# A change to a kernel

A Trainium2 kernel in Tile. Each change is traced through the code before it is run; then its result is given, and at the end why.

## The inputs

From the reference program:

~~~python
D_MODEL = 1024
BATCH = 1
SEQ = 512
DEPTH = 2
MLA_HEADS = 8
MLA_NOPE = 64
MLA_ROPE = 32
MLA_V = 64
Q_LORA = 384
KV_LORA = 256
MLA_WIDTH = MLA_HEADS * MLA_V
DIL_PAIRS = ((128, 1), (512, 4), (2048, 16))
DIL_GROUPS = 3
DIL_HEADS = 8
DIL_HD = 64
DIL_WIDTH = DIL_HEADS * DIL_HD
ROT_DIM = DIL_HD // 4
MIX_WIDTH = MLA_WIDTH + DIL_WIDTH
ROPE_THETA = 500000.0
Q_BLOCK = 128
EPS = 1e-6
IN_SPLITS = (Q_LORA, KV_LORA, MLA_ROPE, MLA_WIDTH, 3 * DIL_GROUPS * DIL_WIDTH, DIL_WIDTH)
IN_WIDTH = Q_LORA + KV_LORA + MLA_ROPE + MLA_WIDTH + 3 * DIL_GROUPS * DIL_WIDTH + DIL_WIDTH
GRID_W = 64
CTX_LEN = 256
N_Q_HEADS = 8
N_KV_HEADS = 2
HEAD_DIM = 64
Q_PER_KV = N_Q_HEADS // N_KV_HEADS
ATTN_WIDTH = N_Q_HEADS * HEAD_DIM
KV_WIDTH = N_KV_HEADS * HEAD_DIM
ROPE_THETA_2 = 10000.0
POOL_WINDOWS = (2, 4, 8, 16)
POOL_GROUP = 128
POOL_WIDTH = POOL_GROUP * len(POOL_WINDOWS)
SG_GROUPS = 4
SG_GROUP_WIDTH = 128
SG_CHUNK = 128
SG_WIDTH = SG_GROUPS * SG_GROUP_WIDTH
CONV_K = 3
def setup_inputs(seed=0):
    out = dict(first_inputs(seed))
    for name, value in second_inputs(seed + 1).items():
        if name != "x":
            out[name + "_2"] = value
    return out
def setup_inputs(seed=0):
    import zlib
    import numpy as np
    out = dict(_drawn_inputs(seed))
    spreads = {}
    factors = {'norm_g': 8.0,
     'q_norm_g': 8.0,
     'kv_norm_g': 8.0,
     'ctx_2': 5.451,
     'q_gain_2': 8.0,
     'k_gain_2': 8.0,
     'sg_gain_2': 4.651,
     'router_g_b_2': 20.897,
     'router_e_b_2': 22.484,
     'sg_b_2': 3.356}
    for name, (base, spread) in spreads.items():
        noise = np.random.default_rng([zlib.crc32(name.encode()), seed]).standard_normal(out[name].shape)
        drawn = base * np.exp(spread * noise) if base else spread * noise
        out[name] = __import__('jax').numpy.asarray(drawn.astype(out[name].dtype))
    for name, factor in factors.items():
        out[name] = (out[name] * factor).astype(out[name].dtype)
    return out
~~~

## The kernel

This version passes the check below. Parts that the changes do not touch are left out, as marked.

~~~python
from itertools import chain, islice, repeat, zip_longest
import ml_dtypes
import numpy as np
import concourse.bass as bass
import concourse.tile as tile
from concourse import mybir
F32 = mybir.dt.float32
F32R = mybir.dt.float32r
BF16 = mybir.dt.bfloat16
I32 = mybir.dt.int32
U32 = mybir.dt.uint32
AF = mybir.ActivationFunctionType
# ... lines 13 to 18 left out
P = 128
# ... lines 20 to 38 left out
def layout(inp):
# ... lines 40 to 46 left out
    for L in range(2):
        wk = _kp(w[L])
        wc.append(_cat([wk[:, :, 0:336], wk[:, :, 336:672]]))
        vs = []
        for half in range(2):
            for g in range(3):
                c0 = 1184 + ((g * 3 + 2) * 8 + 4 * half) * 64
                vs.append(wk[:, :, c0 : c0 + 256])
        wv.append(_cat(vs))
        qs = []
        for hp in range(4):
            for t, g in QK_ORDER:
                qs.append(wk[:, :, _dil_cols(g, t, hp)])
        wqk.append(_cat(qs))
        gs = []
        for c0 in (672, 5792):
            for hp in range(4):
                gs.append(wk[:, :, c0 + hp * P : c0 + (hp + 1) * P])
        wg.append(_cat(gs))
# ... lines 66 to 68 left out
        for half in range(2):
            cols = [h * 96 + 64 + half * 16 + j for h in range(8) for j in range(16)]
            ms.append(uq[:, :, cols])
        for half in range(2):
            cols = [h * 128 + 64 + d for h in range(4 * half, 4 * half + 4) for d in range(64)]
            ms.append(ukv[:, :, cols])
        for hp in range(4):
            cols = [h * 96 + d for h in (2 * hp, 2 * hp + 1) for d in range(64)]
            ms.append(uq[:, :, cols])
            cols = [h * 128 + d for h in (2 * hp, 2 * hp + 1) for d in range(64)]
            ms.append(ukv[:, :, cols])
        wm.append(_cat(ms))
        ok = _kp(f["w_out"][L])
        os_ = []
        for grp in range(4):
            for n in range(2):
                os_.append(ok[:, 2 * grp : 2 * grp + 2, n * 512 : (n + 1) * 512])
        wo.append(_cat(os_))
# ... lines 87 to 124 left out
    for key in ("even_w_out_2", "odd_w_out_2"):
        ok = _kp(f[key][0])
        mo.append(_cat([
# ... lines 128 to 137 left out
    for L in range(2):
        for e in range(16):
            gk, uk, dk = _kp(f["w_gate_2"][L, e]), _kp(f["w_up_2"][L, e]), _kp(f["w_down_2"][L, e])
            gu = np.concatenate([gk, uk], axis=2)
            me.append(_cat([gu, dk[:, :, 0:512], dk[:, :, 512:1024]]))
# ... lines 143 to 146 left out
def constants():
# ... lines 148 to 191 left out
    for w in (2, 4, 8, 16):
        ic.append(w / (np.clip(tt + w - w // 2, 0, S) - np.clip(tt - w // 2, 0, S)))
# ... lines 194 to 208 left out
class Phase:
# ... lines 210 to 219 left out
    def __exit__(self, *a):
# ... lines 221 to 223 left out
        for tags in self.groups:
            for tag in tags:
                k.of.pop(tag, None)
# ... lines 227 to 230 left out
class K:
    def __init__(self, tc, ins, sb, ps, dr):
        self.tc, self.nc, self.I, self.sb, self.ps, self.dr = tc, tc.nc, ins, sb, ps, dr
# ... lines 234 to 238 left out
        self.of = {}
# ... lines 240 to 246 left out
    def t(self, shape, tag, bufs, dt=F32):
        pool = self.sb if tag in ("wraw", "whi", "wlo", "cath", "catl") else self.two if tag == "big" else self.of.get(tag, self.pool)
        if TAGS is not None:
            n = int(np.prod(shape[1:])) * (2 if dt == BF16 else 4)
            key = (pool.name, tag)
            TAGS[key] = max(TAGS.get(key, 0), n * bufs)
        return pool.tile(shape, dt, tag=tag, bufs=bufs, name=self.nm(tag))
# ... lines 254 to 273 left out
    def bank(self, tag, dt=F32):
        bufs = {"mm": 3, "s": 2, "pt": 2, "av": 1}[tag]
        return self.ps.tile([P, 512], dt, tag=tag, bufs=bufs, name=self.nm("ps" + tag))
    def raw(self, src, off, n):
        raw = self.t([P, n], "wraw", 4)
        self.nc.sync.dma_start(raw, src[:, off : off + n])
        return raw
    def weights(self, src, off, n, gate=None, raw=None, sub=None, tag=None):
        nc = self.nc
        if raw is None:
            raw = self.raw(src, off, n)
        if gate is not None:
            m = gate.shape[-1]
            r3 = raw.rearrange("p (a b) -> p a b", b=m)
            nc.gpsimd.tensor_tensor(r3, r3, gate.unsqueeze(1).to_broadcast([P, n // m, m]), ALU.mult)
        hi = self.t([P, n], *(tag or ("whi", 3)), F32R)
        lo = self.t([P, n], *(tag or ("wlo", 3)), F32R)
        self.split_to(hi, lo, raw, sub)
        if self.extra is not None:
            for _ in range(self.rate):
                next(self.extra, None)
        return hi, lo
    def mm3(self, out, lhs, rhs, first, last):
        mm = self.nc.tensor.matmul
        mm(out, lhs[0], rhs[0], start=first, stop=False)
        mm(out, lhs[0], rhs[1], start=False, stop=False)
        mm(out, lhs[1], rhs[0], start=False, stop=last)
    def fm(self, w, nk, rhs):
        acc = self.bank("mm")
        for c in range(nk):
            wc = (w[0][:, c * P : (c + 1) * P], w[1][:, c * P : (c + 1) * P])
            self.mm3(acc, wc, rhs[c], c == 0, c == nk - 1)
        return acc
    def copy(self, out, in_):
        self.flip ^= 1
        if self.flip:
            self.nc.scalar.activation(out, in_, AF.Copy)
        else:
            self.nc.vector.tensor_copy(out, in_)
    def rsqrt(self, ss, n, eps=True):
        out = []
        run(self.rsqrt_steps(ss, n, out.append, eps))
# ... lines 316 to 339 left out
    def split_to(self, hi, lo, src, sub=None):
        self.nc.scalar.activation(hi, src, AF.Copy)
        (sub or self.nc.vector).tensor_tensor(lo, src, hi.bitcast(F32), ALU.subtract)
    def transpose_norm(self, xn, hT, i):
        run(self.norm_steps(xn, hT, i))
    def norm_steps(self, xn, hT, i):
        nc = self.nc
        for q in range(2):
            pt = self.bank("pt")
            for j in range(4):
                k = 4 * q + j
                nc.tensor.transpose(pt[:, j * P : (j + 1) * P], xn[:, k * P : (k + 1) * P], self.ident)
            src = pt.rearrange("p (k t) -> p k t", k=4)
            c0 = i * P
            ks = slice(4 * q, 4 * q + 4)
            self.split_to(hT[0][:, ks, c0 : c0 + P], hT[1][:, ks, c0 : c0 + P], src)
# ... lines 356 to 366 left out
def weave(units, fill):
    total, done, j = sum(c for c, _ in fill), 0.0, 0
    for u, unit in enumerate(units):
# ... lines 370 to 374 left out
def block1_layer(k, L, x, hT):
    nc, I, t, fm = k.nc, k.I, k.t, k.fm
# ... lines 377 to 384 left out
    def wc_weights(half):
        return [
            k.weights(I["wc"][L], half * 2688 + k0_ * 336, nk * 336, raw=raws[k0_ // 3] if half == 0 else None,
                      tag=("v4", 10) if half == 0 and k0_ < 6 else None, sub=nc.gpsimd if L and half == 0 else None)
            for k0_, nk in chunks
        ]
    def latents(half, i):
        acc = k.bank("mm")
        for c in range(8):
            w = wc[half][c // 3]
            o = (c % 3) * 336
            k.mm3(acc[:, 0:336], tok(c, slice(i * P, (i + 1) * P)),
                  (w[0][:, o : o + 336], w[1][:, o : o + 336]), c == 0, c == 7)
        dst = cts[i][:, half * 336 : (half + 1) * 336]
        if L and half == 0:
            nc.scalar.activation(dst, acc[:, 0:336], AF.Copy)
# ... lines 401 to 412 left out
    def normal(i, xn):
# ... lines 414 to 416 left out
        elif not L:
            wc.append(wc_weights(0))
    if L:
# ... lines 420 to 426 left out
        def turned(i):
            nc.scalar.activation(us[i], us[i], AF.Copy, scale=rss[i])
            return k.norm_steps(us[i], hT, i)
        with k.tc.manual_schedule(engines={ENG.PE, ENG.SP, ENG.Pool, ENG.Activation, ENG.DVE}):
# ... lines 431 to 448 left out
            wc.append(wc_weights(1))
# ... lines 450 to 457 left out
    def qk(hp):
        out = qks[hp] = {}
        tiles = []
        R = []
        def block(b):
            if b % 4 == 0:
                R.append(t([P, 512], "rope", 3))
            tt, g = QK_ORDER[b]
            acc = fm(k.weights(I["wqk"][L], (hp * 6 + b) * 1024, 1024), 8, hfm)
            if (tt, g) == (1, 0):
# ... lines 468 to 471 left out
                nc.scalar.activation(body, acc, AF.Copy)
            else:
                dst = body = t([P, 512], "qk", 10)
                nc.scalar.activation(
                    dst.rearrange("p (r l) -> p r l", r=4),
                    acc.rearrange("p (l r) -> p r l", r=4),
                    AF.Copy,
# ... lines 479 to 481 left out
            tiles.append(body)
# ... lines 483 to 485 left out
        def rope():
            dil_cs = t([P, 2, 512], "v4", 10)
            nc.sync.dma_start(dil_cs, I["dil_cs"])
            for j in range(2):
# ... lines 490 to 495 left out
                else:
                    for sl, perm in ((slice(0, 32), "p (r l) -> p r l"), (slice(32, 64), "p (r l) -> p l r")):
# ... lines 498 to 504 left out
    def vproj(half):
        vs = vss[half] = {}
        ws = {}
        def tile(g, i):
            if i == 0:
                base = (half * 3 + g) * 2048
                ws[g] = [k.weights(I["wv"][L], base + c * 1024, 1024) for c in range(2)]
                vs[g] = t([P, 4, 256], "v4", 10)
            acc = k.bank("mm")
            sl = slice(i, 512, 4) if g else slice(i * P, (i + 1) * P)
            for c in range(8):
                w, o = ws[g][c // 4], (c % 4) * 256
                k.mm3(acc[:, 0:256], tok(c, sl), (w[0][:, o : o + 256], w[1][:, o : o + 256]), c == 0, c == 7)
            if g:
                nc.scalar.activation(vs[g][:, i, :], acc[:, 0:256], AF.Copy, scale=0.5)
            else:
                for src, dst in ((0, 64), (64, 0)):
                    nc.scalar.activation(vs[g][dst : dst + 64, (i + (src > 0)) % 4, :], acc[src : src + 64, 0:256], AF.Copy, scale=0.5)
        return [(2.6, lambda g=g, i=i: tile(g, i)) for g in (1, 2, 0) for i in range(4)]
    def gate(which, hp):
        def step():
            acc = fm(k.weights(I["wg"][L], (which * 4 + hp) * 1024, 1024), 8, hfm)
# ... lines 527 to 530 left out
    def wout(grp, ws=None):
        ws = ws or []
        def halves(i):
            if not ws:
                ws.extend(k.weights(I["wo"][L], grp * 2048 + n * 1024, 1024) for n in range(2))
            cat = cats[grp]
            for n in range(2):
                acc = k.bank("mm")
                for b in range(2):
                    cs = slice(i * P, (i + 1) * P)
                    w = ws[n]
                    k.mm3(acc, (cat[0][:, b, cs], cat[1][:, b, cs]),
# ... lines 543 to 547 left out
    def proj(hp):
        w = []
        def query():
            w.append(k.weights(I["wm"][L], 1792 + hp * 640, 640, tag=None if hp else ("k0", 2)))
            qa = fm(w[0], 3, cT[0:3])
            for e in range(2):
                h = 2 * hp + e
                q = t([96, 512], "qk", 10)
                nc.scalar.activation(q[0:64, :], qa[e * 64 : e * 64 + 64, :], AF.Copy, scale=-MLA_SCALE)
# ... lines 557 to 559 left out
        def key():
            ka = fm((w[0][0][:, 384:640], w[0][1][:, 384:640]), 2, cT[3:5])
            for e in range(2):
# ... lines 563 to 565 left out
                mq[2 * hp + e].append(kt)
# ... lines 567 to 573 left out
    if len(wc) < 2:
        wc.append(wc_weights(1))
# ... lines 576 to 591 left out
    def latent(b):
        pt = k.bank("pt")
        for i in range(4):
            nc.tensor.transpose(pt[:, i * P : (i + 1) * P], cts[i][:, b * P : (b + 1) * P], ident)
        c_ = t([P, 2, 512], "v4", 10, F32R)
        nc.scalar.activation(c_[:, 0, :], pt, AF.Copy, scale=gs[:, b : b + 1])
        nc.vector.scalar_tensor_tensor(c_[:, 1, :], pt, gs[:, b : b + 1], c_[:, 0, :].bitcast(F32), op0=ALU.mult, op1=ALU.subtract)
        cT.append((c_[:, 0, :], c_[:, 1, :]))
# ... lines 600 to 616 left out
    pt = k.bank("pt")
    for i in range(4):
        nc.tensor.transpose(pt[0:32, i * P : (i + 1) * P], ko[:, i, :], ident)
    krT = t([32, 512], "krT", 1)
    k.copy(krT, pt[0:32, :])
    w1 = k.weights(I["wm"][L], 0, 768)
    w2 = k.weights(I["wm"][L], 768, 1024)
    qx = []
    for b in range(2):
        qx.append(fm((w1[0][:, b * 384 : (b + 1) * 384], w1[1][:, b * 384 : (b + 1) * 384]), 3, cT[0:3]))
# ... lines 627 to 637 left out
    for half in range(2):
        v = t([P, 4, 256], "v4", 10)
        for i in range(4):
            acc = k.bank("mm")
            for c in range(2):
                o = half * 512 + c * 256
                ct = cT[3 + c]
                k.mm3(acc[:, 0:256], (ct[0][:, i * P : (i + 1) * P], ct[1][:, i * P : (i + 1) * P]),
                      (w2[0][:, o : o + 256], w2[1][:, o : o + 256]), c == 0, c == 1)
            nc.scalar.activation(v[:, i, :], acc[:, 0:256], AF.Copy, scale=0.5)
        vm.append(v)
# ... lines 649 to 657 left out
    def scores(u):
# ... lines 659 to 662 left out
        rows = slice(e * 64, e * 64 + 64)
# ... lines 664 to 667 left out
        cs = slice(i * P, (i + 1) * P)
        if not dil:
            q, kt = mq[hh]
            nc.tensor.matmul(sp, q[:, cs], kt, start=True, stop=True)
# ... lines 672 to 674 left out
        else:
# ... lines 676 to 685 left out
            nc.tensor.matmul(sp[:, 256:384], q1[rows, cs], k1[rows, cs], start=True, stop=True)
            nc.tensor.matmul(sp[:, 384:512], q2[rows, cs], k2[rows, cs], start=True, stop=True)
# ... lines 688 to 691 left out
    def transposed(u):
        h, i = u // 4, u % 4
        hd = heads[h]
        pt = k.bank("pt")
        for j in range(4):
            nc.tensor.transpose(pt[:, j * P : (j + 1) * P], hd.pr[i][:, j * P : (j + 1) * P], ident)
# ... lines 698 to 701 left out
        k.copy(dst, pt.rearrange("p (j q) -> p j q", j=4))
    def values(h):
        dil, hh = h // 8, h % 8
        e, hp = hh % 2, hh // 2
        rows = slice(e * 64, e * 64 + 64)
# ... lines 707 to 732 left out
        if e == 1:
# ... lines 734 to 743 left out
            k.split_to(cat[0][:, hp % 2, :], cat[1][:, hp % 2, :], sg)
# ... lines 745 to 766 left out
    for w, fill in enumerate(fills):
# ... lines 768 to 770 left out
    if L:
        k.kvw = [k.weights(I["ew"], c * 1024, 1024) for c in range(2)]
    w3 = wout(3, [k.weights(I["wo"][L], 6144 + n * 1024, 1024, tag=("v4", 10) if n else None) for n in range(2)])
# ... lines 774 to 781 left out
def adaln(k, rows):
    nc, I, t = k.nc, k.I, k.t
# ... lines 784 to 792 left out
    for L in range(2):
# ... lines 794 to 802 left out
        for j in (*range(16, 48), *range(16)):
            if L == 0 and j == 0:
                sC = cond("c_ctx")
            w = t([P, D], "wraw", 4)
# ... lines 807 to 842 left out
def wout2(k, src, grp, cat, x, g1B):
    ws = [k.weights(src, (grp * 2 + n) * 1024, 1024, gate=g1B[:, n * 512 : (n + 1) * 512]) for n in range(2)]
    def tiles():
        for i in range(4):
            for n in range(2):
                acc = k.bank("mm")
                for b in range(2):
                    cs = slice(i * P, (i + 1) * P)
                    w = ws[n]
                    k.mm3(acc, (cat[0][:, b, cs], cat[1][:, b, cs]),
# ... lines 853 to 857 left out
def token_acc(k, ws, lhs, nk, acc=None, c0=None):
    acc = k.bank("mm") if acc is None else acc
    for c in range(nk) if c0 is None else range(c0, c0 + 4):
        w = ws[c // 4]
        o = (c % 4) * 256
        k.mm3(acc[:, 0:256], lhs(c), (w[0][:, o : o + 256], w[1][:, o : o + 256]), c == 0, c == nk - 1)
    return acc
def tokmajor(k, ws, lhs, nk, dst):
    k.copy(dst, token_acc(k, ws, lhs, nk)[:, 0:256])
def hparts(hT):
    fmv = [(hT[0][:, c, :], hT[1][:, c, :]) for c in range(8)]
    def tok(i):
        sl = slice(i * P, (i + 1) * P)
        return lambda c: (hT[0][:, c, sl], hT[1][:, c, sl])
    return fmv, tok
def ctx_steps(k):
    nc, I, t = k.nc, k.I, k.t
# ... lines 875 to 887 left out
    def project(i):
# ... lines 889 to 892 left out
        acc = token_acc(k, k.kvw, lambda c: (aT[i][0][:, c, :], aT[i][1][:, c, :]), 8)
        nc.scalar.activation(T[:, i, :], acc[:, 0:256], AF.Copy)
# ... lines 895 to 901 left out
    def scale():
        T, rs = Tc["t"], []
        yield from k.rsqrt_steps(Tc["ss"], 4, rs.append)
# ... lines 905 to 908 left out
    def keys():
        T = Tc["t"]
        pt = k.bank("pt")
        for i in range(2):
            nc.tensor.transpose(pt[:, i * P : (i + 1) * P], T[:, i, 0:128], k.ident)
        KcT = t([P, D], "v4", 10)[:, 0:256]
        nc.scalar.activation(KcT, pt[:, 0:256], AF.Copy)
# ... lines 916 to 918 left out
def twice(k, dst, src):
    for half in (slice(0, 64), slice(64, 128)):
        k.nc.scalar.activation(dst[0][half, :], src, AF.Copy)
        k.nc.vector.tensor_tensor(dst[1][half, :], src, dst[0][half, :].bitcast(F32), ALU.subtract)
def even_mixer(k, x, rows):
    nc, I, t = k.nc, k.I, k.t
# ... lines 925 to 949 left out
    def final(i):
        nc.scalar.activation(x[:, i, :], x[:, i, :], AF.Copy, scale=rss[i][:, 0:1])
# ... lines 952 to 968 left out
    def finish(h0, nh):
        hs = slice(h0 * 64, (h0 + nh) * 64)
        for i in range(4):
            sq = t([P, 768], "pr", 3)[:, 0 : nh * 64]
            nc.scalar.activation(sq, T[i][:, hs], AF.Square, scale=0.125)
            v.tensor_reduce(ss[:, h0 * 4 + i * nh : h0 * 4 + (i + 1) * nh], sq.rearrange("p (h d) -> p h d", d=64), AX.X, ALU.add)
            a3 = T[i][:, hs].rearrange("p (h d) -> p h d", d=64)
            nc.gpsimd.tensor_tensor(a3, a3, gB[:, h0 : h0 + nh, :], ALU.mult)
            a5 = T[i][:, hs].rearrange("p (h a b d) -> p h a b d", h=nh, a=2, b=2)
# ... lines 978 to 988 left out
        for i in range(4):
            a3 = T[i][:, hs].rearrange("p (h d) -> p h d", d=64)
            v.tensor_tensor(a3, a3, rs[:, i * nh : (i + 1) * nh].unsqueeze(2).to_broadcast([P, nh, 64]), ALU.mult)
    def normal(i):
        acc = k.bank("mm")
# ... lines 994 to 996 left out
        nc.scalar.activation(T[i][:, 0:128], acc[:, 0:128], AF.Copy)
        nc.scalar.activation(V[:, i, :], acc[:, 128:256], AF.Copy)
    project, scale, keys = k.ctx
    turned = lambda i: k.norm_steps(us[i], hT, i)
    with k.tc.manual_schedule(engines={ENG.PE, ENG.SP, ENG.Pool, ENG.Activation, ENG.DVE}):
# ... lines 1002 to 1025 left out
        ahead = [k.weights(I["ew"], 2048, 1024)]
# ... lines 1027 to 1031 left out
    def query_weights(n):
        ws = ahead + [k.weights(I["ew"], (2 + 2 * n + c) * 1024, 1024) for c in range(len(ahead), 2)]
        ahead.clear()
        return ws
    def query(n, ws):
        for i in range(4):
            tokmajor(k, ws, tok(i), 8, T[i][:, 128 + n * 256 : 128 + (n + 1) * 256])
    pooled, cats = {}, {}
    def pool_weights(b):
        return k.weights(I["ew"], (6 + b) * 1024, 1024)
    def pool_means(b, w=None):
        acc = k.fm(w or pool_weights(b), 8, hfm)
# ... lines 1044 to 1046 left out
        nc.scalar.activation(p[:, 64:576], acc, AF.Copy)
        w = 2 << b
        wp = t([P, 512], *k.v4)
        nc.scalar.activation(wp, acc, AF.Copy, scale=float(w))
# ... lines 1051 to 1062 left out
    def pool_mix(b):
# ... lines 1064 to 1069 left out
        nc.scalar.activation(hi, y, AF.Copy, scale=psc[:, b : b + 1])
        v.scalar_tensor_tensor(lo, y, psc[:, b : b + 1], hi.bitcast(F32), op0=ALU.mult, op1=ALU.subtract)
    def wout(grp):
        tiles = []
        def half(i):
            if i == 0:
                tiles.append(wout2(k, I["mo"][0], grp, cats[grp], x, g1B))
# ... lines 1077 to 1079 left out
    def queries(hp):
        ptq = k.bank("pt")
        for i in range(4):
            nc.tensor.transpose(ptq[:, i * P : (i + 1) * P], T[i][:, (hp + 1) * P : (hp + 2) * P], ident)
        for e in range(2):
            rows_ = slice(e * 64, e * 64 + 64)
            Q = Qs[(hp, e)] = t([P, 512], "Q", 4, F32R)
            nc.scalar.activation(Q[0:64, :], ptq[rows_, :], AF.Copy, scale=-0.125)
            v.scalar_tensor_tensor(Q[64:128, :], ptq[rows_, :], -0.125, Q[0:64, :].bitcast(F32), op0=ALU.mult, op1=ALU.subtract)
    def scores(u):
        hp, i, e = u // 8, u % 8 // 2, u % 2
        g, cs = hp // 2, slice(i * P, (i + 1) * P)
        sx, sc = k.bank("s"), k.bank("mm")
        for part in range(2):
            nc.tensor.matmul(sx, Qs[(hp, e)][:, cs], Kx[g][part], start=part == 0, stop=part == 1)
        for part in range(2):
            nc.tensor.matmul(sc[:, 0:256], Qs[(hp, e)][:, cs], Kc[g][part], start=part == 0, stop=part == 1)
# ... lines 1097 to 1107 left out
    def transposed(u):
        PT = PTs[u] = t([P, 6, P], "PT", 4)
        for nk, o in ((4, 0), (2, 4)):
            pt = k.bank("pt")
            for j in range(nk):
                nc.tensor.transpose(pt[:, j * P : (j + 1) * P], prs[u][:, (o + j) * P : (o + j + 1) * P], ident)
            k.copy(PT[:, o : o + nk, :], pt[:, 0 : nk * P].rearrange("p (j q) -> p j q", j=nk))
    def values(u):
        hp, i = u // 8, u % 8 // 2
        g, cs = hp // 2, slice(i * P, (i + 1) * P)
        if i == 0:
            k.av = k.bank("av")
        for kt in range(6):
            vv = V[:, kt, g * 64 : g * 64 + 64] if kt < 4 else ckv[:, kt * P - 256 + g * 64 : kt * P - 192 + g * 64]
            for e in range(2):
                nc.tensor.matmul(k.av[e * 64 : e * 64 + 64, cs], vv, PTs[u - 1 + e][:, kt, :], start=kt == 0, stop=kt == 5)
        if i == 3:
# ... lines 1125 to 1127 left out
            k.split_to(cat[0][:, hp % 2, :], cat[1][:, hp % 2, :], k.av)
# ... lines 1129 to 1136 left out
    ws = query_weights(1)
    finish(0, 6)
    query(1, ws)
# ... lines 1140 to 1146 left out
    ptx = k.bank("pt")
# ... lines 1148 to 1164 left out
    for w, fill in enumerate(fills):
# ... lines 1166 to 1168 left out
def odd_mixer(k, x, rows):
    nc, I, t = k.nc, k.I, k.t
# ... lines 1171 to 1184 left out
    for n in range(2):
        ws = k.ahead[2 * n : 2 * n + 2]
        if n:
            ws.append(k.weights(I["ow"], 3072, 1024))
        for i in range(4):
            tokmajor(k, ws, tok(i), 8, v[:, i, n * 256 : (n + 1) * 256])
# ... lines 1191 to 1200 left out
    def block(kind, b):
        return k.fm(k.weights(I["ow"], (4 + kind * 4 + b) * 1024, 1024), 8, hfm)
    def conv(b, cat):
        hx = t([P, 512], "qk", 8)
        nc.scalar.activation(hx, block(0, b), AF.Copy)
# ... lines 1206 to 1214 left out
        k.split_to(cat[0][:, b % 2, :], cat[1][:, b % 2, :], zc)
    def spatial(g, cat):
# ... lines 1217 to 1223 left out
        k.split_to(cat[0][:, g % 2, :], cat[1][:, g % 2, :], y)
# ... lines 1225 to 1247 left out
SMALL = ("iota", "tri", "info", "rw", "lg", "sm", "cmp", "rank", "G", "lgr", "gm", "ge", "gsum", "e2", "w1", "w2", "sec", "We", "Ws",
         "Ab", "pos", "pos16", "most", "over", "oh", "row", "spread", "ix", "ws", "vinf", "vpos", "ivx", "ivw",
         "rs_v2", "rs_y2", "rs_h2", "rs_u2")
def moe(k, L, x, rows, out):
    nc, I, t, tc = k.nc, k.I, k.t, k.tc
# ... lines 1253 to 1274 left out
    def turned(i):
        src = ys[i]
        tT = tTs[i] = xgs[i].rearrange("p (c t) -> p c t", c=8)
        for q in range(2):
            pt = k.bank("pt")
            for j in range(4):
                nc.tensor.transpose(pt[:, j * P : (j + 1) * P], src[:, (4 * q + j) * P : (4 * q + j + 1) * P], ident)
            nc.scalar.activation(tT[:, 4 * q : 4 * q + 4, :], pt.rearrange("p (k t) -> p k t", k=4), AF.Copy)
    def logits(i):
# ... lines 1284 to 1286 left out
        nc.scalar.activation(lgr[:, i, :], o, AF.Copy)
# ... lines 1288 to 1290 left out
    def scaled(i, engine):
        engine.tensor_tensor(ys[i], x[:, i, :], A, ALU.mult)
# ... lines 1293 to 1297 left out
    def modulate(i, engine, cs=slice(0, D)):
        if engine is v:
            v.scalar_tensor_tensor(ys[i][:, cs], ys[i][:, cs], rss[i], sh[:, cs], op0=ALU.mult, op1=ALU.add)
        else:
            nc.scalar.activation(ys[i][:, cs], ys[i][:, cs], AF.Copy, scale=rss[i])
            engine.tensor_tensor(ys[i][:, cs], ys[i][:, cs], sh[:, cs], ALU.add)
        if cs.stop == D:
# ... lines 1305 to 1320 left out
        r = rank[:, i, :].rearrange("p (g e) -> p g e", e=4)
        v.tensor_reduce(r, gt, AX.X, ALU.add)
        yield
        v.tensor_scalar(G[:, i, :], rank[:, i, 0:4], 0.0, None, op0=ALU.is_equal)
        yield
        Gb = G[:, i, :].unsqueeze(2).to_broadcast([P, 4, 4])
        v.scalar_tensor_tensor(Ab[:, i, :].rearrange("p (g e) -> p g e", e=4), r[:, 1:5, :], 2.0, Gb, op0=ALU.is_lt, op1=ALU.mult)
        yield
    def before(i):
        o = rt[:, i * 16 : i * 16 + 16]
        for j in range(i):
            nc.tensor.matmul(o, tri[:, P : 2 * P], Ab[:, j, :], start=j == 0, stop=False)
        nc.tensor.matmul(o, tri[:, 0:P], Ab[:, i, :], start=i == 0, stop=True)
    def spots():
        o = rt[:, 0:64].rearrange("p (i e) -> p i e", e=16)
        v.tensor_scalar(pos, Ab, -8192.0, 8192.0, op0=ALU.mult, op1=ALU.add)
        v.tensor_tensor(pos16, pos, o, ALU.add)
        v.tensor_tensor(pos, pos, o, ALU.add)
    def second(i):
        r = rank[:, i, :].rearrange("p (g e) -> p g e", e=4)
        Gb = G[:, i, :].unsqueeze(2).to_broadcast([P, 4, 4])
        v.scalar_tensor_tensor(sec[:, i, :].rearrange("p (g e) -> p g e", e=4), r[:, 1:5, :], 1.0, Gb, op0=ALU.is_equal, op1=ALU.mult)
    def places(dst, e_pos, e_info, c0=0, c1=5):
        oh = t([P, 4, P], "oh", 2, BF16)
        o = dst[:, c0:c1]
        if c0 == 0:
            nc.tensor.matmul(o, tri[:, P : 2 * P], tri[:, 2 * P + 16 : 2 * P + 16 + c1], start=True, stop=False)
        v.tensor_tensor(oh, iota.unsqueeze(1).to_broadcast([P, 4, P]), e_pos.to_broadcast([P, 4, P]), ALU.is_equal)
        for i in range(4):
            nc.tensor.matmul(o, oh[:, i, :], e_info[:, i, c0:c1], start=c0 > 0 and i == 0, stop=i == 3)
    def indices(src, n, nm):
        gi = t([P, n], nm, 5, U32)
        with nc.allow_low_precision(reason="sums of small whole numbers"):
            v.tensor_reduce(gi, src[:, :, 0:2], AX.X, ALU.add)
        return gi
    def slot_weights(src, n, nm):
        ws = t([P, n], nm, 5)
        v.tensor_reduce(ws, src[:, :, 2:5], AX.X, ALU.add)
        return ws
    idx, wts = [], []
    def place(e0, n, c0=0, c1=5):
        pix = rt[:, 64:144].rearrange("p (e c) -> p e c", c=5)
        for e in range(e0, e0 + n):
            places(pix[:, e, :], pos16[:, :, e : e + 1], info[:, :, e, :], c0, c1)
        if c0 == 0:
            gi = indices(pix[:, e0 : e0 + n, :], n, "ix")
            idx.extend(gi[:, j : j + 1] for j in range(n))
        if c1 == 5:
            ws = slot_weights(pix[:, e0 : e0 + n, :], n, "ws")
            wts.extend(ws[:, j : j + 1] for j in range(n))
    def fetch(gi, xg):
        nc.gpsimd.indirect_dma_start(
            out=xg, out_offset=None, in_=tscr, in_offset=bass.IndirectOffsetOnAxis(ap=gi, axis=0),
            bounds_check=S - 1, oob_is_err=False,
        )
        return xg
    wsrc = lambda e: I["me"][L * 16 + e]
    def gate_up(e):
        raw = t([P, 4096], "big" if e % 4 < 2 else "bigm", 2)
        for c2 in range(2):
            hs = slice(c2 * 2048, (c2 + 1) * 2048)
            nc.sync.dma_start(raw[:, hs], wsrc(e)[:, hs])
        return [raw[:, c * 1024 : (c + 1) * 1024] for c in range(4)]
    def transposed(pts):
        xT = (t([P, 8, P], "xTh", 2, F32R), t([P, 8, P], "xTl", 2, F32R))
        for q, pt in enumerate(pts):
            ks = slice(4 * q, 4 * q + 4)
            k.split_to(xT[0][:, ks, :], xT[1][:, ks, :], pt.rearrange("p (k t) -> p k t", k=4))
        return xT
    def turn(xg):
        def banks():
            for q in range(2):
                pt = k.bank("pt")
                for j in range(4):
                    nc.tensor.transpose(pt[:, j * P : (j + 1) * P], xg[:, (4 * q + j) * P : (4 * q + j + 1) * P], ident)
                yield pt
        return transposed(banks())
    raws = [gate_up(e) for e in range(4)]
    raw0 = raws[0]
    pre = []
# ... lines 1401 to 1413 stand in the diff
        logits(0)
        modulate(0, nc.gpsimd)
        k.arrive(1)
        square(2)
        scaled(2, v)
        turned(1)
        k.arrive(1)
        turned(2)
        logits(1)
        modulate(1, nc.gpsimd)
        both(rms(2, 1), route(0))
        modulate(2, v)
        k.arrive(1)
        scaled(3, v)
        square(3)
        logits(2)
        turned(3)
        both(rms(3, 1), route(1))
        modulate(3, v)
        if out is None:
            k.next = brow(k, rows[1], 1, ("cath", 1)), brow(k, rows[1], 0, ("catl", 1))
        logits(3)
        split0(1, nc.gpsimd)
        for i in range(2):
            before(i)
        both(route(2), route(3))
        before(2)
        before(3)
        spots()
        place(0, 1, 0, 2)
        fetch(idx[0], xgs[0])
        split0(2, nc.gpsimd)
        for j in range(4):
            second(j)
        place(1, 3, 0, 2)
        fetch(idx[1], xgs[1])
    def store(y, gi):
        nc.gpsimd.indirect_dma_start(
            out=xbuf, out_offset=bass.IndirectOffsetOnAxis(ap=gi, axis=0), in_=y, in_offset=None,
            bounds_check=S - 1, oob_is_err=False, compute_op=ALU.add,
        )
    def hidden(gu):
        th = t([P, 256], "pr", 2)
        nc.scalar.activation(th, gu[:, 0:256], AF.Tanh, scale=0.5)
        v.scalar_tensor_tensor(th, th, 1.0, gu[:, 0:256], op0=ALU.add, op1=ALU.mult)
        v.tensor_tensor(th, gu[:, 256:512], th, ALU.mult)
        return th
    def up(e):
        xT = turn(fetch(idx[e], xgs[e % 4]) if e > 1 else xgs[e])
        gu = k.bank("s")
        raw = raws[e] if e < len(raws) else gate_up(e)
        for c1 in range(4):
            w = pre[c1] if e == 0 and c1 < 3 else k.weights(None, 0, 1024, raw=raw[c1])
            for cc in range(2):
                c = c1 * 2 + cc
                k.mm3(gu, (xT[0][:, c, :], xT[1][:, c, :]),
# ... lines 1470 to 1489 stand in the diff
            store(y, idx[e])
        return y
    gm, ge, gs = small([P, 4], "gm"), small([P, 4, 4], "ge"), small([P, 4], "gsum")
    e2, w1, w2, Ws = small([P, 4], "e2"), small([P, 4], "w1"), small([P, 4], "w2"), small([P, 4, 16], "Ws")
    def weigh():
        L5 = lg.rearrange("p i (g e) -> p i g e", e=4)
        Gb = G.unsqueeze(3).to_broadcast([P, 4, 4, 4])
        v.tensor_reduce(gm, lg[:, :, 0:4], AX.X, ALU.max)
        v.tensor_tensor(ge, lg[:, :, 0:4], gm.unsqueeze(2).to_broadcast([P, 4, 4]), ALU.subtract)
        nc.scalar.activation(ge, ge, AF.Exp)
        v.tensor_reduce(gs, ge, AX.X, ALU.add)
        v.scalar_tensor_tensor(We, sec, 2.0, Ab, op0=ALU.mult, op1=ALU.subtract)
        Wv = We.rearrange("p i (g e) -> p i g e", e=4)
        v.tensor_tensor(Wv, Wv, L5[:, :, 1:5, :], ALU.mult)
        v.tensor_reduce(e2, We, AX.X, ALU.add)
        nc.scalar.activation(e2, e2, AF.Exp)
        v.scalar_tensor_tensor(gs, e2, 1.0, gs, op0=ALU.add, op1=ALU.mult)
        v.reciprocal(gs, gs)
        v.tensor_scalar(w1, gs, 0.5, None, op0=ALU.mult)
        v.tensor_tensor(w2, w1, e2, ALU.mult)
        v.tensor_tensor(w2, w2, w1, ALU.subtract)
        wide = lambda w: w.unsqueeze(2).to_broadcast([P, 4, 16])
        v.tensor_tensor(We, Ab, wide(w1), ALU.mult)
        v.tensor_tensor(Ws, sec, wide(w2), ALU.mult)
        v.tensor_tensor(We, We, Ws, ALU.add)
        for c in range(2, 4):
            v.tensor_copy(info[:, :, :, c], We)
            v.tensor_tensor(We, We, info[:, :, :, c], ALU.subtract)
        v.tensor_copy(info[:, :, :, 4], We)
    total = k.bank("mm")
    for j in range(4):
        nc.tensor.matmul(total[:, 0:16], tri[:, P : 2 * P], Ab[:, j, :], start=j == 0, stop=j == 3)
    most = small([P, 1], "most")
    v.tensor_reduce(most, total[:, 0:16], AX.X, ALU.max)
    over = small([P, 1], "over", I32)
    v.tensor_scalar(over, most, -float(P), 0.0, op0=ALU.add, op1=ALU.max)
    reg = nc.values_load(over[0:1, 0:1], min_val=0, max_val=S)
    with tc.If(reg > 0):
        spare = t([P, D], "y", 4)
        nc.gpsimd.memset(spare, 0.0)
        weigh()
        with tc.For_i(0, 16, 1) as ev:
            inf = t([P, 4, 5], "vinf", 1, BF16)
            v.tensor_copy(inf, info[:, :, bass.ds(ev, 1), :].rearrange("p i o c -> p i (o c)"))
            for part in range(1, 4):
                ps_ = t([P, 4, 1], "vpos", 1, BF16)
                v.tensor_scalar(ps_, pos[:, :, bass.ds(ev, 1)], -float(P * part), None, op0=ALU.add)
                px = k.bank("mm")
                places(px[:, 0:5], ps_, inf)
                p5 = px[:, 0:5].rearrange("p (e c) -> p e c", c=5)
                gi, wv = indices(p5, 1, "ivx"), slot_weights(p5, 1, "ivw")
                xg = fetch(gi, spare)
                xT = t([P, D], "wraw", 4).rearrange("p (c t) -> p c t", c=8)
                for q in range(2):
                    pt = k.bank("pt")
                    for j in range(4):
                        nc.tensor.transpose(pt[:, j * P : (j + 1) * P], xg[:, (4 * q + j) * P : (4 * q + j + 1) * P], ident)
                    k.copy(xT[:, 4 * q : 4 * q + 4, :], pt.rearrange("p (k t) -> p k t", k=4))
                gu = k.bank("s")
                for c2 in range(4):
                    raw = t([P, 1024], "wraw", 4)
                    nc.sync.dma_start(raw, I["me"][bass.ds(ev + L * 16, 1), :, c2 * 1024 : (c2 + 1) * 1024].rearrange("o p n -> p (o n)"))
                    for cc in range(2):
                        c = c2 * 2 + cc
                        nc.tensor.matmul(gu, xT[:, c, :], raw[:, cc * 512 : (cc + 1) * 512], start=c == 0, stop=c == 7)
                hm = hidden(gu)
# ... lines 1556 to 1562 stand in the diff
                    raw = t([P, 1024], "wraw", 4)
                    o0 = 4096 + n * 1024
                    nc.sync.dma_start(raw, I["me"][bass.ds(ev + L * 16, 1), :, o0 : o0 + 1024].rearrange("o p n -> p (o n)"))
                    acc = k.bank("mm")
                    for c in range(2):
                        nc.tensor.matmul(acc, hs[:, c * P : (c + 1) * P], raw[:, c * 512 : (c + 1) * 512], start=c == 0, stop=c == 1)
                    ns = slice(n * 512, (n + 1) * 512)
# ... lines 1570 to 1575 stand in the diff
            v.tensor_copy(row, idx[15])
            spread = t([P, 4, P], "spread", 1, F32R)
            for i in range(4):
# ... lines 1579 to 1584 stand in the diff
            down(e, hm)
# ... lines 1586 to 1593 stand in the diff
    k.hT = hT = [t([P, 8, 512], "big", 2, F32R) for _ in range(2)]
    A1, sh1 = k.next
    rss.clear()
    us = [t([P, D], "xg", 4) for _ in range(4)]
    def added(i):
        for n in range(2):
            ns = slice(n * 512, (n + 1) * 512)
            acc = k.bank("mm")
            nc.tensor.matmul(acc, spread[:, i, :], yh[:, ns], start=True, stop=False)
            nc.tensor.matmul(acc, spread[:, i, :], yl[:, ns], start=False, stop=True)
            v.tensor_tensor(x[:, i, ns], acc, x[:, i, ns], ALU.add)
            yield
        nc.scalar.activation(t([P, D], "y", 4), x[:, i, :], AF.Square, scale=float(D ** -0.5), accum_out=ss[:, i : i + 1])
        (nc.gpsimd if i else v).tensor_tensor(us[i], x[:, i, :], A1, ALU.mult)
    def normed(i):
        v.scalar_tensor_tensor(us[i], us[i], rss[i], sh1, op0=ALU.mult, op1=ALU.add)
    with tc.manual_schedule(engines={ENG.PE, ENG.Pool, ENG.Activation, ENG.DVE, ENG.SP}):
        k.ahead = [k.weights(I["ow"], c * 1024, 1024) for c in range(2)]
        y = down(15, hm)
        for i in range(4):
            nc.sync.dma_start(x[:, i, :], xbuf[i * P : (i + 1) * P, :])
        yh, yl = t([P, D], "y", 4, F32R), t([P, D], "y", 4, F32R)
        for n in range(2):
            ns = slice(n * 512, (n + 1) * 512)
            k.split_to(yh[:, ns], yl[:, ns], y[:, ns])
        run(added(0))
        run(added(1))
        both(rms(0, 1), added(2))
        normed(0)
        both(rms(1, 1), added(3))
        k.transpose_norm(us[0], hT, 0)
        normed(1)
        both(rms(2, 1), rms(3, 1))
        k.transpose_norm(us[1], hT, 1)
        normed(2)
        k.transpose_norm(us[2], hT, 2)
        normed(3)
        k.ahead.append(k.weights(I["ow"], 2048, 1024))
        k.transpose_norm(us[3], hT, 3)
def body(tc, I, out, stop=None):
    nc = tc.nc
    with (
        tc.tile_pool(name="sb", bufs=1) as sb,
        tc.tile_pool(name="ps", bufs=1, space=PSUM) as ps,
        tc.tile_pool(name="dr", bufs=1, space=DRAM) as dr,
    ):
        k = K(tc, I, sb, ps, dr)
        x = sb.tile([P, 4, D], F32, name="x")
        def dump():
            for i in range(4):
                nc.sync.dma_start(out[i * P : (i + 1) * P, :], x[:, i, :])
        k.ctx_kv = dr.tile([P, 512], F32, name="ctx_kv")
        k.xbuf = dr.tile([S, D], F32, name="xbuf")
        rows = {}
        def tables():
            k.dil_mask = k.pool.tile([P, 4, 512], BF16, name="dil_mask")
            nc.sync.dma_start(k.dil_mask, I["dil_mask"])
            k.mla_cs_tm = k.pool.tile([P, 2, 4, 16], F32, name="mla_cs_tm")
            nc.sync.dma_start(k.mla_cs_tm, I["mla_cs_tm"])
        with k.phase("two"):
            k.two = k.pool
            with tc.manual_schedule(engines={mybir.EngineType.PE, mybir.EngineType.SP}):
                first = Phase(k, "one", (), True)
                late = Phase(k, "late", (LATE,), False, "right")
                first.__enter__()
                late.__enter__()
                hT = [k.t([P, 8, 512], "big", 2, F32R) for _ in range(2)]
                k.rows = rows
                k.extra = adaln(k, rows)
                k.late = tables
                k.gB = k.t([P, D], "v4", 10)
                for i in range(4):
                    nc.sync.dma_start(x[:, i, :], I["x"][i * P : (i + 1) * P, :])
                    if i == 0:
                        k.ident = k.const("ident", [P, P])
                        nc.sync.dma_start(k.gB, I["norm_g"][0:1, :].to_broadcast([P, D]))
                opened = []
                def turn():
                    if not opened:
                        first.close()
                        opened.append(Phase(k, "early", (EARLY,), False).__enter__())
                        k.v4 = ("e4", 7)
                    else:
                        late.close()
                        opened.append(Phase(k, "even", (), True, "right").__enter__())
                k.turn = turn
                for L in range(2):
                    block1_layer(k, L, x, hT)
                    k.late = None
                k.extra = None
                even_mixer(k, x, rows)
                for ph in reversed(opened):
                    ph.close()
            if stop == "h0m":
                return dump()
            with k.phase("moe0", SMALL, ("v4",), ("xg",), ("y",), ("bigm",)):
                moe(k, 0, x, rows, None)
            if stop == "h1":
                return dump()
            with k.phase("odd", ("PT", "gc", "rope", "pr", "qk", "k0"), ("v4",)):
                odd_mixer(k, x, rows)
            if stop == "h1m":
# ... lines 1696 to 1712 left out
~~~

## The check

Each version is built for the chip and then run in the instruction-level simulator with its race detector on. The run must end, and the outputs must be finite and agree with the reference within bounds. A version can fail by a data race, a semaphore race, a deadlock, NaN or inf, wrong values, a read of memory that it has not written, or a refusal by the build. The simulator fills memory that was never written with NaN and refuses most reads of bytes that still belong to an earlier tile. Tile gives a tile its slot at its first write; tiles of one tag take their slots in the order in which the code first writes them, while other ready work may be reordered; a deadlock over slots is found when the kernel is built.

## Change 1, to the kernel above

~~~diff
--- before.py
+++ after.py
@@ -1401,13 +1401,13 @@
     def split0(c, engine):
         pre.append(k.weights(None, 0, 1024, raw=raw0[c], sub=engine))
     with tc.manual_schedule(engines={ENG.PE, ENG.Pool, ENG.Activation, ENG.DVE}):
-        split0(0, nc.gpsimd)
         k.arrive()
         square(0)
-        scaled(0, nc.gpsimd)
+        scaled(0, v)
         k.arrive()
         square(1)
-        scaled(1, v)
+        scaled(1, nc.gpsimd)
+        split0(0, nc.gpsimd)
         run(rms(0, 2))
         turned(0)
         k.arrive(1)
@@ -1470,20 +1470,23 @@
                       (w[0][:, cc * 512 : (cc + 1) * 512], w[1][:, cc * 512 : (cc + 1) * 512]), c == 0, c == 7)
         hm = hidden(gu)
         return hm
+    downs = []
+    def down_weights(e):
+        for n in range(2):
+            downs.append(k.weights(wsrc(e), 4096 + n * 1024, 1024, sub=(None, nc.gpsimd)[n], tag=None))
     def down(e, hm):
         pt = k.bank("pt")
         for j in range(2):
             nc.tensor.transpose(pt[:, j * P : (j + 1) * P], hm[:, j * P : (j + 1) * P], ident)
-        hs = t([P, 256], "hs", 2)
-        nc.scalar.activation(hs, pt[:, 0:256], AF.Copy)
+        hs = t([P, 256], "hs", 1, F32R), t([P, 256], "hsl", 1, F32R)
+        k.split_to(*hs, pt[:, 0:256])
         y = t([P, D], "y", 4)
-        ws = t([P, 1024], "wraw", 4), t([P, 1024], "wraw", 4)
-        for n, w in enumerate(ws):
-            nc.sync.dma_start(w, wsrc(e)[:, 4096 + n * 1024 : 4096 + (n + 1) * 1024])
-        for n, w in enumerate(ws):
+        for n in range(2):
+            w = downs.pop(0)
             acc = k.bank("mm")
             for c in range(2):
-                nc.tensor.matmul(acc, hs[:, c * P : (c + 1) * P], w[:, c * 512 : (c + 1) * 512], start=c == 0, stop=c == 1)
+                cs = slice(c * 512, (c + 1) * 512)
+                k.mm3(acc, (hs[0][:, c * P : (c + 1) * P], hs[1][:, c * P : (c + 1) * P]), (w[0][:, cs], w[1][:, cs]), c == 0, c == 1)
             ns = slice(n * 512, (n + 1) * 512)
             v.scalar_tensor_tensor(y[:, ns], acc, wts[e], g2B[:, ns], op0=ALU.mult, op1=ALU.mult)
         if e < 15 or out is not None:
@@ -1556,7 +1559,7 @@
                 pt = k.bank("pt")
                 for j in range(2):
                     nc.tensor.transpose(pt[:, j * P : (j + 1) * P], hm[:, j * P : (j + 1) * P], ident)
-                hs = t([P, 256], "hs", 2)
+                hs = t([P, 256], "hs", 1)
                 k.copy(hs, pt[:, 0:256])
                 y = t([P, D], "y", 4)
                 for n in range(2):
@@ -1570,6 +1573,7 @@
                     v.scalar_tensor_tensor(y[:, ns], acc, wv, g2B[:, ns], op0=ALU.mult, op1=ALU.mult)
                 store(y, gi)
     hm = up(0)
+    down_weights(0)
     for e in range(15):
         if e == 3 and out is None:
             row = small([P, 1], "row")
@@ -1579,6 +1583,8 @@
                 v.tensor_scalar(spread[:, i, :], iota, row, -float(P * i), op0=ALU.subtract, op1=ALU.is_equal)
         if e < 14:
             nxt = up(e + 1)
+            if e:
+                down_weights(e)
             if e == 0:
                 weigh()
                 place(0, 4, 2, 5)
@@ -1586,8 +1592,10 @@
             if e < 3:
                 place(4 * e + 4, 4)
             hm = nxt
+    down_weights(14)
     down(14, hm)
     hm = up(15)
+    down_weights(15)
     if out is not None:
         down(15, hm)
         return
~~~

### Trace

1. The hunks in order.
- Hunk 1 moves `split0(0, nc.gpsimd)` behind `scaled(1, ...)` and swaps the engines of `scaled(0)` and `scaled(1)`. It touches `ys[0]`, `ys[1]`, `pre[0]` and tags "whi"/"wlo".
- Hunk 2 adds `downs` and `down_weights(e)`: two `k.weights` calls, tags "wraw" (4), "whi" (3), "wlo" (3). In `down`, `hs` becomes an F32R pair (tags "hs" and "hsl", 1 buf each) and `mm3` replaces the plain matmul.
- Hunk 3 lowers "hs" from 2 bufs to 1 in the overflow branch.
- Hunk 4 adds `down_weights(0)` right after `hm = up(0)`.
- Hunk 5 adds `down_weights(e)` after `up(e + 1)` for e from 1 to 13.
- Hunk 6 adds `down_weights(14)` and `down_weights(15)`.

2. Hunk 1, data. `scaled(i)` reads `x[:, i, :]` and `A` and writes `ys[i]`, both SBUF, as the assignment to either engine in the old code requires; GpSimd touches no PSUM here. `k.arrive()` still precedes each `scaled`. `split0` appends in the order c = 0, 1, 2, so `pre[c1]` still matches `raw0[c1]`. `raw0` comes from `gate_up`, traced before the block. `run(rms(0, 2))` follows both `square` calls. The body of `k.arrive` is left out.

3. Hunk 1, slots. `pre[0..2]` take three "whi" and three "wlo" slots until `up(0)` reads them, as before. The move only delays the first of those writes on ScalarE and GpSimd. It waits for earlier mixer weights to be released, whose matmuls come before this block in the code, and a later position in the fixed order adds no cycle.

4. Hunk 2, operands. `k.weights(wsrc(e), 4096 + n * 1024, 1024)` loads columns 4096..5119 and 5120..6143, the same ranges the old DMA read, `dk[:, :, 0:512]` and `dk[:, :, 512:1024]` of `layout`. `w[0][:, cs]` with `cs` 0:512 and 512:1024 selects contraction chunk c, as `w[:, c * 512 : (c + 1) * 512]` did. For n = 1 the subtract runs on GpSimd over `raw` and `hi`, both SBUF, with an F32R output. For `hs`, `split_to` uses ScalarE then VectorE with one PSUM input, `pt[:, 0:256]`, and one SBUF input; the Trainium skill, page "PSUM — Partial Sum Buffer", allows VectorE one tensor input from PSUM. Columns 0:256 of `pt` are the two transposes just written. `mm3` sets `start` only on the first of six matmuls and `stop` on the last, in a full bank of its own. The dropped lo×lo term is negligible against fp32.

5. Tags "hs" and "hsl". All users of "hs" now ask for 1 buf; the sizes are 256 × 4 = 1024 bytes. "hs" shrinks by 1 KiB and "hsl" adds 1 KiB. "hsl" is not in `SMALL` or the phase groups, so `self.of.get(tag, self.pool)` sends it to `k.pool`, like "hs". No growth. With one slot, `hs` of `down(e)` waits for the matmuls of `down(e - 1)`, which come earlier in the code and do not depend on `down(e)`.

6. The `downs` queue. Line 1585 `down(e, hm)` sits in the loop; it is printed at the depth of `if e < 14`'s body. e = 0: `down_weights(0)` pushed two before the loop, `down(0)` pops two. e = 1: push 1, pop 1. e = 13: push 13, pop 13. After the loop: push 14, `down(14)` pops; `up(15)`, push 15, `down(15)` pops later. Every expert receives its own weights.

7. Slots on the first trip. Can the three "whi" slots carry the order `up(0)`, `down_weights(0)`, `up(1)`, `down(0)`? First writes of "whi" in code order: pre0, pre1, pre2, u0c3, d0n0, d0n1, u1c0, u1c1, u1c2, u1c3. The tiles of `up(0)` free once its `mm3` calls finish. d0n0 and d0n1 then hold two slots until `down(0)` runs its matmuls. One slot remains, and u1c0..u1c3 pass through it one after the other, each freed by its own six matmuls. Each of those needs `xT` from `turn(xgs[1])` and bank "s" (2 bufs, `gu` of expert 0 is released after `hidden`). None of it needs d0, so `up(1)` completes with one slot; "wlo" has the same count.

8. Could the reverse hold, `down(0)` needing something blocked? It needs `wts[0]` from `weigh()` and `place(0, 4, 2, 5)`, a "pt" bank, an "mm" bank and a "y" slot. "pt" order: two for `turn` in `up(1)`, then the one in `down(0)`; the first two free after their `split_to` into "xTh"/"xTl" (2 bufs, expert 0's and expert 1's). "pr" (2): `hm` of experts 0 and 1. No entry depends on a "whi" slot beyond the single circulating one, and the cycle does not form.

9. Middle trip, e = 7. "whi" order: u8c0..u8c3, d7n0, d7n1, then `down(7)` frees both, then u9c0. d7n0 needs a slot freed by `up(8)`, which is independent of `down(7)`. "wraw": `up` uses "big"/"bigm" raws, so only the two down loads use "wraw", and they free after their splits.

10. Last trips. d14n0, d14n1, `down(14)`, u15c0..c3, d15n0, d15n1. With `out` set, `down(15, hm)` follows at once and releases them.

11. Last trip with `out is None` (`moe(k, 0, x, rows, None)`). d15n0 and d15n1 hold two "whi" and two "wlo" slots. The next lines are `k.ahead = [k.weights(I["ow"], c * 1024, 1024) for c in range(2)]` and then `y = down(15, hm)`, inside `manual_schedule` over PE, Pool, Activation, DVE and SP. ahead0 takes the third slot and keeps it until `odd_mixer`. ahead1 needs a fourth: its `nc.scalar.activation(hi, src, AF.Copy)` waits until d15n0 is released, which happens after the `mm3` of `down(15)` for n = 0.

12. Those matmuls read `hs[0]`, written by `nc.scalar.activation` in `k.split_to(*hs, pt[:, 0:256])`, traced after ahead1's activation on the same engine. `hs[1]` comes from VectorE, behind ahead1's `lo` subtract, which waits for a "wlo" slot in the same way. The block fixes the order on Activation and DVE to the written one; the Trainium skill, page "PSUM — Partial Sum Buffer", states that the ScalarE and VectorE queues are strict FIFO. So ahead1's copy waits for d15n0, d15n0 waits for `mm3`, `mm3` waits for `hs[0]`, and `hs[0]` stands behind ahead1's copy. In the old code `down` used no "whi" slot, so two ahead tiles and the later third fitted exactly in three. The exact semantics of `manual_schedule` are not printed; its use throughout to pin engine order is what the cycle rests on.

13. Weighing. Steps 2 to 10 close. Step 12 gives a circular wait over "whi"/"wlo" slots at the end of the first MoE layer, which the build finds. Were the block free to reorder, the `hs` split could go first and the version would likely pass. The forecast is a deadlock.

Verdict before the run: it deadlocks (chance of passing: 10 in 100).

### Result

The version deadlocked.

~~~text
DeadlockException: Deadlock detected!
Tile whi_2978_14082 (needed by I-14084, InstActivation from kernel.py::341) is waiting for a slot of tag 'whi' of pool 'sb' (bufs=3); all of that tag's slots are held by whi_2963_14056, whi_2966_14062, whi_2975_14076.
Tile wraw_3061_14598 (needed by I-14599, InstDMACopy from kernel.py::279) is waiting for a slot of tag 'wraw' of pool 'sb' (bufs=4); all of that tag's slots are held by wraw_2977_14080, wraw_3022_14262, wraw_3037_14413, wraw_3056_14563.
If the tiles on a line above must be live at the same time, raise bufs= for their tag or give some of them another tag.
  line 1717, in kernel: with tile.TileContext(nc) as tc:
~~~

## Trying a fix

Step 12 found this fault. `whi_2978_14082` is ahead1's tile. The holders `whi_2963_14056` and `whi_2966_14062` are expert 15's down weights and `whi_2975_14076` is ahead0's. `wraw_2977_14080` stays held because that split never runs. Tracing `down(15, hm)` before both ahead splits supplies the missing slots.

~~~diff
--- before.py
+++ after.py
@@ -1617,6 +1617,6 @@
         v.scalar_tensor_tensor(us[i], us[i], rss[i], sh1, op0=ALU.mult, op1=ALU.add)
     with tc.manual_schedule(engines={ENG.PE, ENG.Pool, ENG.Activation, ENG.DVE, ENG.SP}):
+        y = down(15, hm)
         k.ahead = [k.weights(I["ow"], c * 1024, 1024) for c in range(2)]
-        y = down(15, hm)
         for i in range(4):
             nc.sync.dma_start(x[:, i, :], xbuf[i * P : (i + 1) * P, :])
~~~

`down(15, hm)` now splits `hs` before either ahead copy, and its matmuls release both down pairs. The ahead tiles, with the third appended later, then need exactly three slots of "whi" and of "wlo". Space is unchanged, and `down` issues no DMA for expert 15 here. The remaining risk is a second fault in `odd_mixer` or the second MoE layer, which the build had not finished scheduling; the counts there look sound. Chance of passing: 86 in 100.

The patched version passed the check.

The pass confirms that the written order, with expert 15's two down pairs now held in "whi" and "wlo", made the cycle; the patched version was not run on a chip. The counts for `odd_mixer` rested in part on left-out lines, and for those the pass is the evidence. The patch cures the fault for the check and keeps all of change 1. It gives up the place of the two ahead splits in front of expert 15's down product. Keeping only the first ahead call in front would also fit three slots, by count. Hunk 1 was not tested alone.

## Why change 1 failed

The rule comes from the code and the message: tag "whi" has `bufs=3`, and a tile keeps its slot until its last access finishes. Where the order on an engine is fixed, at least one of the holders must therefore be able to finish its readers without any instruction that is held up behind the waiting one, directly or through other engines. In the original kernel the same order was safe because `down` took no "whi" or "wlo" slot: its weights stayed in "wraw" and went straight to the matmul.

On a chip. The build stops while the instructions are being ordered, so no program exists and nothing reaches a chip.

The trace in hindsight. The forecast of a deadlock was right. Steps 11 and 12 decided it, and they hold: the counts and the blocked activation are those that the message names. Step 12 rested on the unprinted semantics of `manual_schedule`; the failing run and the pass of the patched version, which changes only the written order, bear that reading out. Step 2 rested on the left-out `k.arrive`; hunk 1 stands unchanged in the patched version. The matching "wlo" wait on VectorE in step 12 is not named by the message, and the same move removes it.

To carry over. When a change prefetches tiles into a shared tag, count its live tiles against `bufs` at every later allocation up to the consumer, including code outside the diff. Inside `manual_schedule`, check whether an instruction that waits for a slot is written ahead, on its engine, of one that the release needs.
